# A change to a kernel

A Trainium2 kernel in Tile for eight cores. Each change is traced through the code before it is run; then its result is given, and at the end why.

## The inputs

From the reference program:

~~~python
D_MODEL = 1024
BATCH = 1
SEQ = 512
DEPTH = 1
HEAD_DIM = 64
N_HEADS_A = 8
N_HEADS_B = 8
WIDTH_A = N_HEADS_A * HEAD_DIM
WIDTH_B = N_HEADS_B * HEAD_DIM
ROPE_DIM = HEAD_DIM // 4
ROPE_THETA = 500000.0
IDX_HEADS = 8
IDX_DIM = 64
TOPK_MAX = 256
BLOCK_Q = 128
D_FF = 4 * D_MODEL
EPS = 1e-6
IN_SPLITS = (WIDTH_A, WIDTH_A, WIDTH_A,
             WIDTH_B, WIDTH_B, WIDTH_B,
             IDX_HEADS * IDX_DIM, IDX_DIM,
             IDX_HEADS,
             D_MODEL, D_MODEL)
IN_COLS = sum(IN_SPLITS)
kernel_name = "hybrid_dsa_stickbreaking_sqrelu_block"
_drawn_inputs = setup_float32
def setup_float32(seed: int = 0) -> dict:
    key = jax.random.key(0)
    ks = jax.random.split(key, 16)
    f32 = jnp.float32
    nrm = lambda k, shape, fan_in: jax.random.normal(k, shape, f32) * (fan_in ** -0.5)
    gain = lambda k: 1.0 + 0.05 * jax.random.normal(k, (DEPTH, D_MODEL), f32)
    return {
        "x": jax.random.normal(ks[0], (BATCH, SEQ, D_MODEL), f32),
        "c": jax.random.normal(ks[1], (BATCH, D_MODEL), f32),
        "w_ada": nrm(ks[2], (DEPTH, D_MODEL, 6 * D_MODEL), D_MODEL),
        "b_ada": 0.01 * jax.random.normal(ks[3], (DEPTH, 6 * D_MODEL), f32),
        "g_pre_mix": gain(ks[4]),
        "w_in": nrm(ks[5], (DEPTH, D_MODEL, IN_COLS), D_MODEL),
        "w_up_a": nrm(ks[6], (DEPTH, WIDTH_A, D_MODEL), WIDTH_A),
        "w_up_b": nrm(ks[7], (DEPTH, WIDTH_B, D_MODEL), WIDTH_B),
        "w_out": nrm(ks[8], (DEPTH, D_MODEL, D_MODEL), D_MODEL),
        "g_post_mix": gain(ks[9]),
        "g_pre_ffn": gain(ks[10]),
        "w_ff1": nrm(ks[11], (DEPTH, D_MODEL, D_FF), D_MODEL),
        "w_ff2": nrm(ks[12], (DEPTH, D_FF, D_MODEL), D_FF),
        "g_post_ffn": gain(ks[13]),
    }
def setup_float32(seed=0):
    import zlib
    import numpy as np
    out = dict(_drawn_inputs(seed))
    spreads = {}
    factors = {'b_ada': 2.92}
    for name, (base, spread) in spreads.items():
        noise = np.random.default_rng([zlib.crc32(name.encode()), seed]).standard_normal(out[name].shape)
        drawn = base * np.exp(spread * noise) if base else spread * noise
        out[name] = __import__('jax').numpy.asarray(drawn.astype(out[name].dtype))
    for name, factor in factors.items():
        out[name] = (out[name] * factor).astype(out[name].dtype)
    return out
def setup_inputs():
    return {k: jnp.asarray(v).astype(jnp.bfloat16) for k, v in setup_float32(0).items()}
~~~

## The kernel

This version passes the check below.

~~~python
import numpy as np
import ml_dtypes
import concourse.bass as bass
import concourse.tile as tile
from concourse import mybir
AF = mybir.ActivationFunctionType
OP = mybir.AluOpType
AX = mybir.AxisListType
BF = mybir.dt.bfloat16
F32 = mybir.dt.float32
RG = [list(range(8))]
EPS = 1e-6
NEG = -1e30
bf16 = ml_dtypes.bfloat16
def input_shard_spec():
    R = ("core_a", "core_b", "hbm")
    return {
        "c": (None, R),
        "w_ada": (None, R, None),
        "w_ff1": (None, None, R),
        "w_ff2": (None, R, None),
    }
def _tables():
    half = 8
    inv = 500000.0 ** (-np.arange(0, 16, 2, dtype=np.float64) / 16)
    ang = np.arange(512, dtype=np.float64)[:, None] * inv[None, :]
    cos, sin = np.cos(ang), np.sin(ang)
    cs = np.zeros((128, 512))
    cs[0:64] = 1.0
    cs[0:8] = cos.T
    cs[8:16] = cos.T
    cs[64:72] = -sin.T
    cs[72:80] = sin.T
    rows = np.concatenate([cos, cos, -sin, sin], axis=1).astype(np.float32)
    k = np.arange(512)
    cm = np.where(k[None, :] <= k[:, None], 0.0, NEG)
    p = np.arange(128)
    d0 = ((p[:, None] < 64) & (p[:, None] == p[None, :] % 64)).astype(np.float64)
    d1 = ((p[:, None] >= 64) & (p[:, None] - 64 == p[None, :] % 64)).astype(np.float64)
    ntri = -(p[:, None] >= p[None, :]).astype(np.float64)
    nones = -np.ones((128, 128))
    strict = np.where(p[None, :] > p[:, None], 0.0, NEG)
    pack = np.concatenate([np.eye(128), d0, d1, ntri, nones, strict], axis=1)
    return cs.astype(bf16), rows, cm.astype(bf16), pack.astype(bf16), (d0 + d1).astype(np.float32)
def kernel(tc, ins, outs):
    nc = tc.nc
    out = outs[0][0]
    cs_np, rows_np, cm_np, pack_np, dsum_np = _tables()
    cs_d = nc.inline_tensor(cs_np, name="tbl_cs")
    rows_d = nc.inline_tensor(rows_np, name="tbl_rows")
    cm_d = nc.inline_tensor(cm_np, name="tbl_cm")
    pack_d = nc.inline_tensor(pack_np, name="tbl_pack")
    dsum_d = nc.inline_tensor(dsum_np, name="tbl_dsum")
    x_d = ins["x"][0]
    win_d = ins["w_in"][0]
    ET = mybir.EngineType
    chain = []
    def dep(a, b, why):
        tc.add_manual_dep(
            a.ins, b.ins.name,
            mybir.DependencyInfo(mybir.DependencyClass.Sync, mybir.DependencyReason.DATA),
            reason=why,
        )
    def load(dst, src, after=None):
        i = nc.sync.dma_start(out=dst, in_=src)
        if after is not None:
            dep(i, after, "pace")
        if len(chain) >= 2:
            dep(i, chain[-2], "pace")
        chain.append(i)
        return i
    def coll(o, i, kind, pat, stream):
        with tc.collective(replica_groups=RG, shared_outs=[o], sems=1, stream=stream) as cc:
            (r,) = cc.sems
            n = cc.remote_dma_broadcast_einops(o, i, remote_sem=r, **{kind: pat})
            cc.wait_inc(r, n, acquire=[o])
    def kslices(src):
        return src.rearrange("(k p) c -> p k c", p=128)
    with tc.sbuf_pool(name="sb", bufs=1) as sb:
        cur_pool = [sb]
        def T(shape, dt, name, **kw):
            return cur_pool[0].tile(shape, dt, name=name, **kw)
        def M(shape, dt, name, **kw):
            return sb.tile(shape, dt, name=name, **kw)
        sb1_cm = tc.sbuf_pool(name="sb1", bufs=1)
        sb1 = sb1_cm.__enter__()
        nc.scalar.preload_act_table_set("natural_log_exp_and_others")
        pid = nc.sync.partition_id()
        r64 = pid * 64
        pidv = nc.vector.partition_id()
        craw = M([128, 1], BF, "craw")
        nc.scalar.dma_start(out=craw[:], in_=ins["c"][0].rearrange("(p o) -> p o", o=1))
        xt = [sb1.tile([128, 1024], BF, name=f"xt{i}") for i in range(4)]
        wadaA = sb1.tile([128, 2048], BF, name="wadaA")
        pack = M([128, 6, 128], BF, "pack")
        for i in range(3):
            nc.sync.dma_start(out=xt[i][:], in_=x_d[128 * i:128 * i + 128, :])
        nc.scalar.dma_start(out=pack[:], in_=pack_d[:, :].rearrange("p (a c) -> p a c", a=6))
        nc.sync.dma_start(out=wadaA[:], in_=ins["w_ada"][0][:, 0:2048])
        nc.sync.dma_start(out=xt[3][:], in_=x_d[384:512, :])
        ident, d0, d1, ntri, nones, strict = (pack[:, i, :] for i in range(6))
        vecr = M([128, 128], BF, "vecr")
        nc.vector.memset(vecr[:], 0.0)
        nc.gpsimd.dma_start(out=vecr[0:48, :], in_=ins["b_ada"][0].rearrange("(a c) -> a c", c=128))
        for i, nm in enumerate(("g_pre_mix", "g_post_mix", "g_pre_ffn", "g_post_ffn")):
            nc.gpsimd.dma_start(out=vecr[48 + 8 * i:56 + 8 * i, :], in_=ins[nm][0].rearrange("(a c) -> a c", c=128))
        wq = M([128, 8, 584], BF, "wq")
        def load_wq(i, after=None):
            return load(wq[:, 2 * i:2 * i + 2, :], kslices(win_d[256 * i:256 * i + 256, 3072:3656]), after)
        load_wq(0)
        cs = M([128, 512], BF, "cs")
        rows = M([64, 32], F32, "rows")
        cm = M([128, 256], BF, "cm")
        dsum = M([128, 128], F32, "dsum")
        eps = M([128, 1], F32, "eps")
        warm = M([128, 512], BF, "warm")
        neg1 = M([128, 1], F32, "neg1")
        nc.gpsimd.memset(warm[:], 0.0)
        nc.vector.memset(eps[:], EPS)
        nc.gpsimd.memset(neg1[:], -1.0)
        hT = M([128, 8, 512], BF, "hT")
        hTo = M([128, 8, 64], BF, "hTo")
        vecs = M([128, 80], F32, "vecs")
        modA = M([128, 16], F32, "modA")
        s1 = M([128, 8], F32, "s1")
        silu = M([128, 1], BF, "silu")
        with tc.psum_pool(name="p1", bufs=1) as p1, tc.manual_schedule(engines={ET.PE, ET.Activation, ET.DVE}):
            pwarm = p1.tile([128, 512], F32, name="pwarm")
            def dummy(n):
                for _ in range(n):
                    nc.tensor.matmul(pwarm[:], warm[:, 0:128], warm[:], start=True, stop=True)
            cden = M([128, 1], F32, "cden")
            nc.scalar.activation(cden[:], craw[:], AF.Exp, scale=-1.0)
            nc.vector.tensor_scalar(cden[:], cden[:], 1.0, None, op0=OP.add)
            nc.vector.reciprocal(cden[:], cden[:])
            nc.vector.tensor_tensor(silu[:], craw[:], cden[:], op=OP.mult)
            ss = M([128, 4], F32, "ss")
            nc.vector.memset(ss[:], 1.0)
            rstd = M([128, 4], F32, "rstd")
            junk = sb1.tile([128, 1024], BF, name="junk")
            junk2 = sb1.tile([128, 1024], BF, name="junk2")
            xn = [sb1.tile([128, 1024], BF, name=f"xn{i}") for i in range(4)]
            tpb = [p1.tile([128, 2, 512], BF, name=f"tpb{i}") for i in range(4)]
            pmod = p1.tile([128, 16], F32, name="pmod")
            pvec = p1.tile([128, 128], BF, name="pvec")
            pm = M([128, 16], F32, "pm")
            pmg = M([128, 8, 16], F32, "pmg")
            def sumsq(i):
                if i % 2 == 0:
                    nc.scalar.activation(junk[:], xt[i][:], AF.Square, accum_out=ss[:, i:i + 1])
                else:
                    nc.vector.scalar_tensor_tensor(junk2[:], xt[i][:], 1.0, xt[i][:], op0=OP.mult, op1=OP.mult, accum_out=ss[:, i:i + 1])
            def norm(i):
                nc.scalar.activation(rstd[:, i:i + 1], ss[:, i:i + 1], AF.Ln, scale=1.0 / 1024, bias=eps[:])
                nc.scalar.activation(rstd[:, i:i + 1], rstd[:, i:i + 1], AF.Exp, scale=-0.5)
                nc.vector.tensor_scalar(xn[i][:], xt[i][:], rstd[:, i:i + 1], None, op0=OP.mult)
            def xpose(i):
                for d in range(8):
                    nc.tensor.transpose(tpb[d // 2][:, d % 2, 128 * i:128 * i + 128], xn[i][:, 128 * d:128 * d + 128], ident)
            dummy(10)
            sumsq(0)
            sumsq(1)
            norm(0)
            sumsq(2)
            norm(1)
            xpose(0)
            nc.tensor.transpose(pvec[:], vecr[:], ident)
            for m in range(16):
                nc.tensor.matmul(pmod[:, m:m + 1], wadaA[:, 128 * m:128 * m + 128], silu[:], start=True, stop=True)
            nc.scalar.copy(pm[:], pmod[:])
            coll(pmg[:], pm[:], "repeat", "R p f -> S p R f", "mod")
            xpose(1)
            sumsq(3)
            norm(2)
            xpose(2)
            norm(3)
            xpose(3)
            dummy(3)
            nc.vector.tensor_copy(vecs[:], pvec[:, 0:80])
            red = nc.vector.tensor_reduce(modA[:], pmg[:].rearrange("p r f -> p f r"), axis=AX.X, op=OP.add)
            nc.vector.tensor_tensor(modA[:], modA[:], vecs[:, 0:16], op=OP.add)
            nc.vector.scalar_tensor_tensor(s1[:], modA[:, 8:16], 1.0, vecs[:, 48:56], op0=OP.add, op1=OP.mult)
            for b in range(4):
                for dd in range(2):
                    d = 2 * b + dd
                    if b % 2 == 0:
                        nc.scalar.activation(hT[:, d, :], tpb[b][:, dd, :], AF.Identity, scale=s1[:, d:d + 1], bias=modA[:, d:d + 1])
                    else:
                        nc.vector.tensor_scalar(hT[:, d, :], tpb[b][:, dd, :], s1[:, d:d + 1], modA[:, d:d + 1], op0=OP.mult, op1=OP.add)
            nc.vector.tensor_copy(hTo[:, 0:4, :], hT[:, 0:4, bass.ds(pidv * 64, 64)])
            nc.vector.tensor_copy(hTo[:, 4:8, :], hT[:, 4:8, bass.ds(pidv * 64, 64)])
        sb1_cm.__exit__(None, None, None)
        load_wq(1)
        load_wq(2, red)
        load_wq(3)
        nc.sync.dma_start(out=cs[:], in_=cs_d[:, :])
        nc.sync.dma_start(out=rows[:], in_=rows_d[bass.ds(r64, 64), :])
        wka = M([128, 8, 128], BF, "wka")
        load(wka[:, :, 0:64], kslices(win_d[:, bass.ds(r64 + 512, 64)]))
        for h in range(2):
            nc.sync.dma_start(out=cm[64 * h:64 * h + 64, :], in_=cm_d[bass.ds(r64, 64), 256 * h:256 * h + 256])
        wvv = M([128, 8, 128], BF, "wvv")
        load(wvv[:, :, 0:64], kslices(win_d[:, bass.ds(r64 + 1024, 64)]))
        load(wvv[:, :, 64:128], kslices(win_d[:, bass.ds(r64 + 2560, 64)]))
        wqkb = M([128, 8, 128], BF, "wqkb")
        load(wqkb[:, :, 0:64], kslices(win_d[:, bass.ds(r64 + 1536, 64)]))
        load(wqkb[:, :, 64:128], kslices(win_d[:, bass.ds(r64 + 2048, 64)]))
        wga = M([128, 8, 128], BF, "wga")
        load(wga[:], kslices(win_d[:, bass.ds(pid * 128 + 3656, 128)]))
        wgb = M([128, 8, 128], BF, "wgb")
        load(wgb[:], kslices(win_d[:, bass.ds(pid * 128 + 4680, 128)]))
        wqa = M([128, 8, 512], BF, "wqa")
        for i in range(2):
            load(wqa[:, 4 * i:4 * i + 4, :], kslices(win_d[512 * i:512 * i + 512, 0:512]))
        wupb = M([64, 8, 1024], BF, "wupb")
        for i in range(2):
            load(wupb[:, 4 * i:4 * i + 4, :], ins["w_up_b"][0][256 * i:256 * i + 256, :].rearrange("(k p) c -> p k c", p=64))
        wadaB = M([128, 4096], BF, "wadaB")
        for i in range(2):
            load(wadaB[:, 2048 * i:2048 * i + 2048], ins["w_ada"][0][:, 2048 + 2048 * i:4096 + 2048 * i])
        nc.sync.dma_start(out=dsum[:], in_=dsum_d[:, :])
        wupa = M([128, 4, 1024], BF, "wupa")
        for i in range(2):
            load(wupa[:, 2 * i:2 * i + 2, :], kslices(ins["w_up_a"][0][256 * i:256 * i + 256, :]))
        wout = M([128, 8, 1024], BF, "wout")
        for i in range(4):
            load(wout[:, 2 * i:2 * i + 2, :], kslices(ins["w_out"][0][256 * i:256 * i + 256, :]))
        xr = M([128, 512], BF, "xr")
        for h in range(2):
            load(xr[64 * h:64 * h + 64, :], x_d[bass.ds(r64, 64), 512 * h:512 * h + 512])
        wf1 = M([128, 8, 512], BF, "wf1")
        for i in range(2):
            load(wf1[:, 4 * i:4 * i + 4, :], kslices(ins["w_ff1"][0][512 * i:512 * i + 512, :]))
        wf2 = M([128, 4, 1024], BF, "wf2")
        for i in range(2):
            load(wf2[:, 2 * i:2 * i + 2, :], kslices(ins["w_ff2"][0][256 * i:256 * i + 256, :]))
        sb2_cm = tc.sbuf_pool(name="sb2", bufs=1, reuse_waits="tile")
        cur_pool[0] = sb2_cm.__enter__()
        p2_cm = tc.psum_pool(name="p2", bufs=1, reuse_waits="tile")
        p2 = p2_cm.__enter__()
        def bank(tag, bufs, dt=F32):
            return p2.tile([128, 512 if dt == F32 else 1024], dt, name="bank" + tag + ("b" if dt == BF else ""), tag=tag, bufs=bufs)
        W_ = lambda dt=F32: bank("w", 3, dt)
        Z_ = lambda: bank("z", 4)
        A_ = lambda: bank("a", 1)
        ms = tc.manual_schedule(engines={ET.PE, ET.Activation, ET.DVE, ET.Pool})
        ms.__enter__()
        def proj(dst, w, n=8):
            for k in range(8):
                nc.tensor.matmul(dst, w[:, k, :], hT[:, k, :], start=(k == 0), stop=(k == 7))
        wki = T([128, 8, 128], BF, "wki")
        nc.gpsimd.memset(wki[:, :, 80:128], 0.0)
        nc.gpsimd.memset(wka[:, :, 80:128], 0.0)
        for a, b in ((0, 4), (4, 8)):
            nc.gpsimd.tensor_copy(wki[:, a:b, 0:64], wq[:, a:b, 512:576])
            nc.gpsimd.tensor_copy(wki[:, a:b, 64:72], wq[:, a:b, 520:528])
            nc.gpsimd.tensor_copy(wki[:, a:b, 72:80], wq[:, a:b, 512:520])
        nc.gpsimd.tensor_copy(wka[:, :, 64:72], wka[:, :, 8:16])
        nc.gpsimd.tensor_copy(wka[:, :, 72:80], wka[:, :, 0:8])
        def q_matmul(w):
            pq = W_()
            for k in range(8):
                nc.tensor.matmul(pq[0:64, :], hTo[:, k, :], w[:, k, 0:512], start=(k == 0), stop=(k == 7))
            return pq
        def rope(q, src, eng, name):
            cosb = rows[:, 0:16].unsqueeze(1).to_broadcast([64, 8, 16])
            t1 = T([64, 8, 16], F32, name + "_t1")
            t2 = T([64, 8, 16], F32, name + "_t2")
            eng.tensor_tensor(t1[:], src[:, :, 0:16], cosb, op=OP.mult)
            eng.tensor_tensor(t2[:, :, 0:8], src[:, :, 8:16], rows[:, 16:24].unsqueeze(1).to_broadcast([64, 8, 8]), op=OP.mult)
            eng.tensor_tensor(t2[:, :, 8:16], src[:, :, 0:8], rows[:, 24:32].unsqueeze(1).to_broadcast([64, 8, 8]), op=OP.mult)
            for e in range(2):
                eng.tensor_tensor(q[:, :, e, 0:16], t1[:], t2[:], op=OP.add)
        def q_transpose(q):
            pt = W_(BF)
            for h in range(8):
                nc.tensor.transpose(pt[:, 64 * h:64 * h + 64], q[:, h, :, :].rearrange("p e d -> p (e d)"), ident[0:64, 0:64])
            return pt
        pk = W_()
        proj(pk[:], wki)
        kki = T([128, 512], BF, "kki")
        nc.vector.tensor_tensor(kki[:], pk[:], cs[:], op=OP.mult)
        pw = W_()
        for k in range(8):
            for e in range(2):
                nc.tensor.matmul(pw[64 * e:64 * e + 64, 0:8], hTo[:, k, :], wq[:, k, 576:584], start=(k == 0), stop=(k == 7), skip_group_check=True)
        wsc = T([128, 8], F32, "wsc")
        nc.scalar.copy(wsc[:], pw[:, 0:8])
        pq = q_matmul(wq)
        dgw = T([128, 4, 128], BF, "dgw")
        for h in range(4):
            nc.vector.tensor_scalar(dgw[:, h, :], ident, wsc[:, 4 + h:5 + h], None, op0=OP.mult)
        qi = T([64, 8, 2, 64], BF, "qi")
        pv = pq[0:64, :].rearrange("p (h d) -> p h d", h=8)
        rope(qi, pv, nc.vector, "qi")
        nc.scalar.activation(qi[:, :, :, 16:64], pv[:, :, 16:64].unsqueeze(2).to_broadcast([64, 8, 2, 48]), AF.Copy)
        pka = W_()
        proj(pka[:], wka)
        pt = q_transpose(qi)
        qdi = T([128, 8, 64], BF, "qdi")
        nc.vector.tensor_copy(qdi[:].rearrange("p h r -> p (h r)"), pt[:, 0:512])
        rel = T([128, 8, 256], BF, "rel")
        kka = T([128, 512], BF, "kka")
        pss = []
        for g in (2, 0, 3, 1):
            ps = Z_()
            for hh in range(2):
                h = 2 * g + hh
                nc.tensor.matmul(ps[0:64, 256 * hh:256 * hh + 256], qdi[:, h, :], kki[:, 0:256], start=True, stop=True, skip_group_check=True)
                nc.tensor.matmul(ps[64:128, 256 * hh:256 * hh + 256], qdi[:, h, :], kki[:, 256:512], start=True, stop=True, skip_group_check=True)
            pss.append((g, ps))
        for g, ps in pss:
            if g >= 2:
                nc.scalar.activation(rel[:, 2 * g:2 * g + 2, :].rearrange("p a b -> p (a b)"), ps[:], AF.Relu)
            else:
                for hh in range(2):
                    h = 2 * g + hh
                    nc.vector.tensor_scalar(rel[:, h, :], ps[:, 256 * hh:256 * hh + 256], 0.0, wsc[:, h:h + 1], op0=OP.max, op1=OP.mult)
        pacc = A_()
        nc.tensor.matmul(pacc[:, 0:256], ident, cm[:], start=True, stop=False)
        order = (4, 5, 0, 1, 6, 7, 2, 3)
        for h in order:
            nc.tensor.matmul(pacc[:, 0:256], dgw[:, h - 4, :] if h >= 4 else ident, rel[:, h, :], start=False, stop=(h == order[-1]))
        S0 = T([128, 256], F32, "S0")
        nc.vector.tensor_copy(S0[:], pacc[:, 0:256])
        nc.vector.tensor_tensor(kka[:], pka[:], cs[:], op=OP.mult)
        SA = T([128, 256], F32, "SA")
        SB = T([128, 256], F32, "SB")
        L = T([128, 128], F32, "L")
        cur, nxt = S0, SA
        for i in range(16):
            nc.vector.max(out=L[:, 8 * i:8 * i + 8], in_=cur[:])
            if i < 15:
                nc.vector.match_replace(out=nxt[:], in_to_replace=L[:, 8 * i:8 * i + 8], in_values=cur[:], imm_value=-3e38)
                cur, nxt = nxt, (SB if nxt is SA else SA)
        kkg = T([128, 8, 512], BF, "kkg")
        coll(kkg[:], kka[:], "repeat", "R p f -> S p R f", "ka")
        va = T([128, 4, 64], BF, "va")
        vb = T([128, 4, 64], BF, "vb")
        pvv = W_()
        for t in range(4):
            for k in range(8):
                nc.tensor.matmul(pvv[:, 128 * t:128 * t + 128], hT[:, k, 128 * t:128 * t + 128], wvv[:, k, :], start=(k == 0), stop=(k == 7))
        pvw = pvv[:].rearrange("p (t c) -> p t c", t=4)
        nc.scalar.copy(va[:], pvw[:, :, 0:64])
        nc.scalar.copy(vb[:], pvw[:, :, 64:128])
        vag = T([128, 8, 4, 64], BF, "vag")
        coll(vag[:], va[:], "repeat", "R p t c -> S p R t c", "va")
        pqk = W_()
        proj(pqk[:], wqkb)
        qb = T([64, 512], BF, "qb")
        kb = T([64, 512], BF, "kb")
        nc.scalar.activation(qb[:], pqk[0:64, :], AF.Copy, scale=0.125)
        nc.scalar.copy(kb[:], pqk[64:128, :])
        pz = [None] * 4
        sp = [None] * 4
        att = [None] * 4
        for j in range(3, -1, -1):
            W = 512 - 128 * j
            pz[j] = Z_()
            nc.tensor.matmul(pz[j][:, 0:W], kb[:, 128 * j:128 * j + 128], qb[:, 128 * j:512], start=True, stop=False, skip_group_check=True)
            nc.tensor.matmul(pz[j][:, 0:128], ident, strict, start=False, stop=True, skip_group_check=True)
        pg = []
        eg = T([128, 2, 512], F32, "eg")
        sg = T([128, 2, 512], BF, "sg")
        for w in (wga, wgb):
            t = W_()
            proj(t[:], w)
            pg.append(t)
        zs = {}
        zc = {}
        for j in range(3, -1, -1):
            W = 512 - 128 * j
            zs[j] = T([128, W], F32, f"zs{j}")
            zc[j] = T([128, W], F32, f"zc{j}")
            sp[j] = T([128, W], BF, f"sp{j}")
            nc.scalar.activation(zc[j][:], pz[j][:, 0:W], AF.Abs)
            nc.scalar.activation(zs[j][:], pz[j][:, 0:W], AF.Relu)
            nc.scalar.activation(zc[j][:], zc[j][:], AF.Exp, scale=-1.0)
            nc.scalar.activation(zc[j][:], zc[j][:], AF.Ln, bias=1.0)
            nc.gpsimd.tensor_tensor(sp[j][:], zc[j][:], zs[j][:], op=OP.add)
        for g in range(2):
            nc.scalar.activation(eg[:, g, :], pg[g][:], AF.Exp, scale=-1.0)
        pqa = q_matmul(wqa)
        qa = T([64, 8, 2, 64], BF, "qa")
        qaf = T([64, 8, 64], F32, "qaf")
        nc.scalar.activation(qaf[:].rearrange("p h d -> p (h d)"), pqa[0:64, :], AF.Copy, scale=0.125)
        rope(qa, qaf, nc.gpsimd, "qa")
        for e in range(2):
            nc.gpsimd.tensor_copy(qa[:, :, e, 16:64], qaf[:, :, 16:64])
        for j in range(3, -1, -1):
            W = 512 - 128 * j
            nc.tensor.matmul(pz[j][:, 0:W], ntri, sp[j][:], start=False, stop=(j == 3), skip_group_check=True)
            for jj in range(j + 1, 4):
                o_ = 128 * (jj - j)
                nc.tensor.matmul(pz[j][:, o_:W], nones, sp[jj][:], start=False, stop=(jj == 3), skip_group_check=True)
            att[j] = T([128, W], BF, f"att{j}")
            nc.scalar.activation(att[j][:], pz[j][:, 0:W], AF.Exp)
        pta = q_transpose(qa)
        qda = T([128, 8, 64], BF, "qda")
        nc.scalar.copy(qda[:].rearrange("p h r -> p (h r)"), pta[:, 0:512])
        pob = A_()
        for j in range(4):
            nc.tensor.matmul(pob[0:64, 128 * j:512], vb[:, j, :], att[j][:], start=(j == 0), stop=(j == 3), skip_group_check=True)
        ob = T([64, 512], BF, "ob")
        nc.scalar.copy(ob[:], pob[0:64, :])
        obg = T([64, 8, 64], BF, "obg")
        coll(obg[:], ob[:].rearrange("p (s f) -> p s f", s=8), "rearrange", "R p S f -> S p R f", "ob")
        nc.gpsimd.tensor_scalar(eg[:], eg[:], 1.0, None, op0=OP.add)
        nc.gpsimd.tensor_tensor(sg[:], eg[:], neg1[:].unsqueeze(1).to_broadcast([128, 2, 512]), op=OP.pow)
        gg = M([128, 8, 2, 64], BF, "gg")
        coll(gg[:], sg[:], "rearrange", "R p g (S f) -> S p R g f", "gg")
        pmB = W_()
        for m in range(32):
            nc.tensor.matmul(pmB[:, m:m + 1], wadaB[:, 128 * m:128 * m + 128], silu[:], start=True, stop=True)
        pmb = T([128, 32], F32, "pmb")
        nc.scalar.copy(pmb[:], pmB[:, 0:32])
        pmbg = T([128, 8, 32], F32, "pmbg")
        coll(pmbg[:], pmb[:], "repeat", "R p f -> S p R f", "mod")
        modB = M([128, 32], F32, "modB")
        r4 = T([128, 4, 32], F32, "r4")
        nc.gpsimd.tensor_tensor(r4[:], pmbg[:, 0:4, :], pmbg[:, 4:8, :], op=OP.add)
        nc.gpsimd.tensor_tensor(r4[:, 0:2, :], r4[:, 0:2, :], r4[:, 2:4, :], op=OP.add)
        nc.gpsimd.tensor_tensor(modB[:], r4[:, 0, :], r4[:, 1, :], op=OP.add)
        nc.gpsimd.tensor_tensor(modB[:], modB[:], vecs[:, 16:48], op=OP.add)
        s2 = M([128, 8], F32, "s2")
        nc.gpsimd.tensor_scalar(s2[:], modB[:, 16:24], 1.0, None, op0=OP.add)
        nc.gpsimd.tensor_tensor(s2[:], s2[:], vecs[:, 64:72], op=OP.mult)
        gcol = M([128, 16], BF, "gcol")
        nc.gpsimd.tensor_tensor(gcol[:, 0:8], modB[:, 0:8], vecs[:, 56:64], op=OP.mult)
        nc.gpsimd.tensor_tensor(gcol[:, 8:16], modB[:, 24:32], vecs[:, 72:80], op=OP.mult)
        pyb = A_()
        for ct in range(8):
            for h in range(8):
                nc.tensor.matmul(pyb[:, 64 * ct:64 * ct + 64], wupb[:, h, 128 * ct:128 * ct + 128], obg[:, h, :], start=(h == 0), stop=(h == 7))
        G = []
        for q in range(2):
            pgm = W_()
            for h in range(2):
                for j in range(4):
                    cc = 8 * q + 4 * h + j
                    nc.tensor.matmul(pgm[64 * h:64 * h + 64, 128 * j:128 * j + 128], gcol[:, cc:cc + 1].to_broadcast([128, 64]), ident, start=True, stop=True)
            Gt = M([128, 512], F32, f"G{q}")
            nc.scalar.copy(Gt[:], pgm[:])
            G.append(Gt)
        pl = []
        for t in range(4):
            p_ = Z_()
            for e in range(2):
                nc.tensor.matmul(p_[64 * e:64 * e + 64, :], qda[:, 2 * t + e, :], kkg[:, 2 * t + e, :], start=True, stop=False, skip_group_check=True)
            pl.append(p_)
        Lsw = T([128, 128], F32, "Lsw")
        nc.scalar.copy(Lsw[0:64, :], L[64:128, :])
        nc.scalar.copy(Lsw[64:128, :], L[0:64, :])
        Lm = T([128, 128], F32, "Lm")
        nc.vector.scalar_tensor_tensor(Lm[:], L[:], -9e29, Lsw[:, ::-1], op0=OP.max, op1=OP.max)
        thr = T([128, 1], F32, "thr")
        nc.vector.tensor_reduce(thr[:], Lm[:], axis=AX.X, op=OP.min)
        mb = T([128, 256], BF, "mb")
        nc.vector.tensor_scalar(mb[:], S0[:], thr[:], NEG, op0=OP.is_lt, op1=OP.mult)
        oT = M([128, 4, 64], BF, "oT")
        tb = M([128, 8, 64], F32, "tb")
        for t in range(4):
            nc.tensor.matmul(pl[t][:, 0:256], d0, mb[:], start=False, stop=False, skip_group_check=True)
            nc.tensor.matmul(pl[t][:, 256:512], d1, mb[:], start=False, stop=True, skip_group_check=True)
        nmx, p, sm, dg, pT = ([None] * 4 for _ in range(5))
        def soft(t):
            nmx[t] = T([128, 1], F32, f"nmx{t}")
            nc.vector.tensor_reduce(nmx[t][:], pl[t][:], axis=AX.X, op=OP.max, negate=True)
            p[t] = T([128, 512], BF, f"p{t}")
            sm[t] = T([128, 1], F32, f"sm{t}")
            nc.scalar.activation(p[t][:], pl[t][:], AF.Exp, bias=nmx[t][:], accum_out=sm[t][:])
        def back(t):
            nc.vector.reciprocal(sm[t][:], sm[t][:])
            dg[t] = T([128, 128], BF, f"dg{t}")
            nc.vector.tensor_scalar(dg[t][:], ident, sm[t][:], None, op0=OP.mult)
            ptp = W_()
            for kt in range(4):
                nc.tensor.matmul(ptp[:, 128 * kt:128 * kt + 128], p[t][:, 128 * kt:128 * kt + 128], dg[t][:], start=True, stop=True)
            return ptp
        def pv_evac(t, ptp):
            pT[t] = T([128, 4, 128], BF, f"pT{t}")
            if t in (0, 1):
                nc.scalar.copy(pT[t][:].rearrange("p a b -> p (a b)"), ptp[:])
            else:
                nc.vector.tensor_copy(pT[t][:].rearrange("p a b -> p (a b)"), ptp[:])
        def pv_mm(t, po):
            for e in range(2):
                for kt in range(4):
                    nc.tensor.matmul(po[64 * e:64 * e + 64, 64 * t:64 * t + 64], vag[:, 2 * t + e, kt, :], pT[t][:, kt, 64 * e:64 * e + 64], start=(kt == 0), stop=(kt == 3), skip_group_check=True)
        soft(0)
        soft(1)
        b0 = back(0)
        soft(2)
        b1 = back(1)
        pv_evac(0, b0)
        soft(3)
        b2 = back(2)
        pv_evac(1, b1)
        b3 = back(3)
        pv_evac(2, b2)
        nc.vector.tensor_tensor(tb[:], pyb[:].rearrange("p (c r) -> p c r", c=8), gg[:, :, 1, :], op=OP.mult)
        pv_evac(3, b3)
        po = A_()
        for t in range(4):
            pv_mm(t, po)
        nc.vector.tensor_copy(oT[:].rearrange("p a b -> p (a b)"), po[:, 0:256])
        pya = W_()
        for ct in range(8):
            for t in range(4):
                nc.tensor.matmul(pya[:, 64 * ct:64 * ct + 64], wupa[:, t, 128 * ct:128 * ct + 128], oT[:, t, :], start=(t == 0), stop=(t == 3))
        ta = M([128, 8, 64], F32, "ta")
        mT = M([128, 8, 64], BF, "mT")
        nc.vector.tensor_tensor(ta[:], pya[:].rearrange("p (c r) -> p c r", c=8), gg[:, :, 0, :], op=OP.mult)
        nc.vector.tensor_tensor(mT[:], ta[:], tb[:], op=OP.add)
        ms.__exit__(None, None, None)
        p2_cm.__exit__(None, None, None)
        sb2_cm.__exit__(None, None, None)
        sb3_cm = tc.sbuf_pool(name="sb3", bufs=1, reuse_waits="tile")
        cur_pool[0] = sb3_cm.__enter__()
        p3_cm = tc.psum_pool(name="p3", bufs=1, reuse_waits="tile")
        p2 = p3_cm.__enter__()
        ms = tc.manual_schedule(engines={ET.PE, ET.Activation, ET.DVE, ET.Pool})
        ms.__enter__()
        py = bank("y", 1)
        for k in range(8):
            for h in range(2):
                nc.tensor.matmul(py[64 * h:64 * h + 64, :], mT[:, k, :], wout[:, k, 512 * h:512 * h + 512], start=(k == 0), stop=(k == 7), skip_group_check=True)
        sq = T([128, 512], BF, "sq")
        def row_rstd(src, name):
            a = T([128, 1], F32, name + "_ss")
            nc.scalar.activation(sq[:], src, AF.Square, accum_out=a[:])
            pb = bank("s", 1)
            nc.tensor.matmul(pb[:, 0:1], dsum[:], a[:], start=True, stop=True)
            r = T([128, 1], F32, name + "_r")
            nc.scalar.activation(r[:], pb[:, 0:1], AF.Ln, scale=1.0 / 1024, bias=eps[:])
            nc.scalar.activation(r[:], r[:], AF.Exp, scale=-0.5)
            return r
        r1 = row_rstd(py[:], "n1")
        x1 = T([128, 512], F32, "x1")
        nc.vector.scalar_tensor_tensor(x1[:], py[:], r1[:], G[0][:], op0=OP.mult, op1=OP.mult)
        nc.vector.tensor_tensor(x1[:], x1[:], xr[:], op=OP.add)
        r2 = row_rstd(x1[:], "n2")
        hn = T([128, 512], BF, "hn")
        nc.vector.tensor_scalar(hn[:], x1[:], r2[:], None, op0=OP.mult)
        h2 = T([128, 8, 64], BF, "h2")
        pth = [bank("t", 2, BF) for _ in range(2)]
        for j in range(4):
            nc.tensor.transpose(pth[j % 2][:, 128 * (j // 2):128 * (j // 2) + 128], hn[:, 128 * j:128 * j + 128], ident)
        for j in range(4):
            for h in range(2):
                dt = 4 * h + j
                src = pth[j % 2][:, 128 * (j // 2) + 64 * h:128 * (j // 2) + 64 * h + 64]
                if j % 2 == 0:
                    nc.vector.tensor_scalar(h2[:, dt, :], src, s2[:, dt:dt + 1], modB[:, 8 + dt:9 + dt], op0=OP.mult, op1=OP.add)
                else:
                    nc.scalar.activation(h2[:, dt, :], src, AF.Identity, scale=s2[:, dt:dt + 1], bias=modB[:, 8 + dt:9 + dt])
        hg = T([128, 8, 8, 64], BF, "hg")
        coll(hg[:], h2[:], "repeat", "R p t f -> S p R t f", "h2")
        u2 = T([128, 4, 512], BF, "u2")
        ur = T([128, 4, 512], BF, "ur")
        for c in range(4):
            pu = bank("u", 3)
            for k in range(8):
                nc.tensor.matmul(pu[:], wf1[:, k, 128 * c:128 * c + 128], hg[:, :, k, :], start=(k == 0), stop=(k == 7))
            nc.scalar.activation(ur[:, c, :], pu[:], AF.Relu)
            nc.vector.tensor_tensor(u2[:, c, :], ur[:, c, :], ur[:, c, :], op=OP.mult)
        zr = []
        for j in range(4):
            zsend = T([128, 2, 512], BF, f"zsend{j}")
            for h in range(2):
                dt = 4 * h + j
                pzz = bank("u", 3)
                for c in range(4):
                    nc.tensor.matmul(pzz[:], wf2[:, c, 128 * dt:128 * dt + 128], u2[:, c, :], start=(c == 0), stop=(c == 3))
                if h == 0:
                    nc.scalar.copy(zsend[:, h, :], pzz[:])
                else:
                    nc.vector.tensor_copy(zsend[:, h, :], pzz[:])
            z = T([128, 8, 2, 64], BF, f"zr{j}")
            coll(z[:], zsend[:], "rearrange", "R p t (S f) -> S p R t f", f"z{j}")
            zr.append(z)
        pf = bank("y", 1)
        for j in range(4):
            for r in range(8):
                nc.tensor.matmul(pf[:, 128 * j:128 * j + 128], zr[j][:, r, :, :], ident, start=(r == 0), stop=(r == 7))
        r3 = row_rstd(pf[:], "n3")
        yf = T([128, 512], F32, "yf")
        nc.vector.scalar_tensor_tensor(yf[:], pf[:], r3[:], G[1][:], op0=OP.mult, op1=OP.mult)
        ob16 = T([128, 512], BF, "ob16")
        nc.vector.tensor_tensor(ob16[:], yf[:], x1[:], op=OP.add)
        og = T([128, 8, 512], BF, "og")
        coll(og[:], ob16[:], "repeat", "R p f -> S p R f", "og")
        ms.__exit__(None, None, None)
        for h in range(2):
            eng = nc.sync if h == 0 else nc.scalar
            eng.dma_start(out=out[:, 512 * h:512 * h + 512].rearrange("(r p) c -> p r c", p=64), in_=og[64 * h:64 * h + 64, :, :])
        p3_cm.__exit__(None, None, None)
        sb3_cm.__exit__(None, None, None)
~~~

## The check

Each version is built for the chip and then run in the instruction-level simulator with its race detector on. The run must end, and the outputs must be finite and agree with the reference within bounds. A version can fail by a data race, a semaphore race, a deadlock, NaN or inf, wrong values, a read of memory that it has not written, or a refusal by the build. The simulator fills memory that was never written with NaN and refuses most reads of bytes that still belong to an earlier tile. Tile gives a tile its slot at its first write; tiles of one tag take their slots in the order in which the code first writes them, while other ready work may be reordered; a deadlock over slots is found when the kernel is built. The race detector takes semaphore waits and drains, with what follows from them, as order. Queue order serves between TensorE's matmuls and transposes, except in the row-tile case below; on another engine it does not order a compute instruction's write after an earlier compute instruction's read, whatever the distance. It also counts as data races, when nothing orders them, two engines on one PSUM bank and 32-partition quadrant, reads included; two matmuls from different row tiles of one tiling mode into one bank and quadrant; and two Pool instructions in which different Q7 cores both read or both write the same 16 partitions, the cores being counted from each operand's start partition. A wait on an engine's compute instruction covers its earlier compute instructions. Most reads of SBUF or PSUM bytes last written under another tensor's name are refused, padding included.

## Change 1, to the kernel above

~~~diff
--- before.py
+++ after.py
@@ -328,11 +328,18 @@
         SB = T([128, 256], F32, "SB")
         L = T([128, 128], F32, "L")
         cur, nxt = S0, SA
-        for i in range(16):
-            nc.vector.max(out=L[:, 8 * i:8 * i + 8], in_=cur[:])
-            if i < 15:
-                nc.vector.match_replace(out=nxt[:], in_to_replace=L[:, 8 * i:8 * i + 8], in_values=cur[:], imm_value=-3e38)
-                cur, nxt = nxt, (SB if nxt is SA else SA)
+        def rounds(lo, hi, fill=None):
+            nonlocal cur, nxt
+            for i in range(lo, hi):
+                nc.vector.max(out=L[:, 8 * i:8 * i + 8], in_=cur[:])
+                if fill:
+                    fill(2 * (i - lo))
+                if i < 15:
+                    nc.vector.match_replace(out=nxt[:], in_to_replace=L[:, 8 * i:8 * i + 8], in_values=cur[:], imm_value=-3e38)
+                    cur, nxt = nxt, (SB if nxt is SA else SA)
+                if fill:
+                    fill(2 * (i - lo) + 1)
+        rounds(0, 8)
         kkg = T([128, 8, 512], BF, "kkg")
         coll(kkg[:], kka[:], "repeat", "R p f -> S p R f", "ka")
         va = T([128, 4, 64], BF, "va")
@@ -346,6 +353,20 @@
         nc.scalar.copy(vb[:], pvw[:, :, 64:128])
         vag = T([128, 8, 4, 64], BF, "vag")
         coll(vag[:], va[:], "repeat", "R p t c -> S p R t c", "va")
+        pg = []
+        eg = T([128, 2, 512], F32, "eg")
+        sg = T([128, 2, 512], BF, "sg")
+        for w in (wga, wgb):
+            t = W_()
+            proj(t[:], w)
+            pg.append(t)
+        for g in range(2):
+            nc.scalar.activation(eg[:, g, :], pg[g][:], AF.Exp, scale=-1.0)
+            nc.gpsimd.tensor_scalar(eg[:, g, :], eg[:, g, :], 1.0, None, op0=OP.add)
+        def recip(i):
+            g, o_ = i // 8, 64 * (i % 8)
+            nc.vector.reciprocal(sg[:, g, o_:o_ + 64], eg[:, g, o_:o_ + 64])
+        rounds(8, 16, recip)
         pqk = W_()
         proj(pqk[:], wqkb)
         qb = T([64, 512], BF, "qb")
@@ -360,13 +381,6 @@
             pz[j] = Z_()
             nc.tensor.matmul(pz[j][:, 0:W], kb[:, 128 * j:128 * j + 128], qb[:, 128 * j:512], start=True, stop=False, skip_group_check=True)
             nc.tensor.matmul(pz[j][:, 0:128], ident, strict, start=False, stop=True, skip_group_check=True)
-        pg = []
-        eg = T([128, 2, 512], F32, "eg")
-        sg = T([128, 2, 512], BF, "sg")
-        for w in (wga, wgb):
-            t = W_()
-            proj(t[:], w)
-            pg.append(t)
         zs = {}
         zc = {}
         for j in range(3, -1, -1):
@@ -379,8 +393,6 @@
             nc.scalar.activation(zc[j][:], zc[j][:], AF.Exp, scale=-1.0)
             nc.scalar.activation(zc[j][:], zc[j][:], AF.Ln, bias=1.0)
             nc.gpsimd.tensor_tensor(sp[j][:], zc[j][:], zs[j][:], op=OP.add)
-        for g in range(2):
-            nc.scalar.activation(eg[:, g, :], pg[g][:], AF.Exp, scale=-1.0)
         pqa = q_matmul(wqa)
         qa = T([64, 8, 2, 64], BF, "qa")
         qaf = T([64, 8, 64], F32, "qaf")
@@ -406,8 +418,6 @@
         nc.scalar.copy(ob[:], pob[0:64, :])
         obg = T([64, 8, 64], BF, "obg")
         coll(obg[:], ob[:].rearrange("p (s f) -> p s f", s=8), "rearrange", "R p S f -> S p R f", "ob")
-        nc.gpsimd.tensor_scalar(eg[:], eg[:], 1.0, None, op0=OP.add)
-        nc.gpsimd.tensor_tensor(sg[:], eg[:], neg1[:].unsqueeze(1).to_broadcast([128, 2, 512]), op=OP.pow)
         gg = M([128, 8, 2, 64], BF, "gg")
         coll(gg[:], sg[:], "rearrange", "R p g (S f) -> S p R g f", "gg")
         pmB = W_()
~~~

### Trace

1. Hunks in order.
 - Hunk 1: the 16-trip selection loop becomes `rounds(lo, hi, fill=None)`. `rounds(0, 8)` is called in its place. Buffers: S0, SA, SB, L.
 - Hunk 2: after the "va" collective, the gate projections (two `W_()` banks, tag w, bufs 3), the `AF.Exp` into eg, a per-g Pool add of 1, `recip` and `rounds(8, 16, recip)` are placed. Buffers: eg, sg.
 - Hunk 3: the old gate projections, which followed pz, are removed.
 - Hunk 4: the old Exp pair, which followed the sp loop, is removed.
 - Hunk 5: the Pool add over all of eg and the `OP.pow` into sg are removed. The coll "gg" stays where it was.

2. Does the Python run? `cur, nxt = S0, SA` binds both names in `kernel`, so `nonlocal cur, nxt` is legal. `SB` and `SA` are read as closure names. `recip` makes `g` and `o_` local. The gate loops reassign `g`, `w` and `t`, and every later use of `t` starts with its own `for t` or with a parameter. The names hold.

3. Is the selection still the same sequence?
 - Trip i=0: max(S0) goes to L[:, 0:8], match_replace writes SA, and cur=SA, nxt=SB.
 - Trip i=1: max(SA) goes to L[:, 8:16], match_replace writes SB, and cur=SB, nxt=SA.
 - Trip i=7 writes SB (odd i writes SB), leaving cur=SB, nxt=SA. `nonlocal` keeps that state.
 - Trip i=8: max(SB) goes to L[:, 64:72], fill(0), match_replace SB to SA, fill(1).
 - Trip i=15: max goes to L[:, 120:128], fill(14), no replace, fill(15).
 L receives all 128 columns, and S0 is never overwritten, so the later `mb` read of S0 stays valid.

4. Does the reciprocal between max and match_replace disturb engine state? The Trainium skill says that match-replace is a pair of MATCH_VALUE_LOAD and MATCH_REPLACE_8, and both come from the single `match_replace` call, whose `in_to_replace=L[...]` names its values. The filler falls outside that call, so the pair stays adjacent in the `manual_schedule` order on DVE. No flop state has to survive the filler.

5. Does the filler leave a DVE write-after-read open? Take i=10, which writes SA. Its last readers are max(9) and match_replace(9). match_replace(10) reads L from max(10), and max(10) reads SB from match_replace(9). Both are true data dependencies that Tile turns into waits, and a wait on an engine's compute instruction covers its earlier compute instructions. The order of SA's write after its readers follows from that chain, with or without a reciprocal in it.

6. Is sg complete before coll "gg" reads it? `g, o_ = i // 8, 64 * (i % 8)`. fill(0) gives g=0, columns 0:64. fill(7) gives g=0, 448:512. fill(8) gives g=1, 0:64. fill(15) gives g=1, 448:512. `2 * (i - lo)` and `+ 1` over i=8..15 produce 0 to 15 once each. All 2×512 columns are written under the name sg, and `coll(gg[:], sg[:], ...)` is traced later, so its dependency is now on DVE rather than Pool.

7. Who writes eg before the reciprocals? For g=0, ACT Exp writes eg[:,0,:], then Pool adds 1 in place. For g=1 the same happens on the other row. `recip` is traced after both. The order ACT to Pool to DVE is a read-after-write chain on the same tile, which Tile tracks. The two Pool adds touch disjoint columns, and each Pool operand starts at partition 0, so core k serves the same 16 partitions in both. No two different cores meet on one group.

8. Is each operand legal? The Pool add reads and writes SBUF only. The reciprocal takes fp32 SBUF in and gives bf16 SBUF out, elementwise. It is not an accumulation, so the low-precision check named in the task has no accumulator to object to. The Trainium skill describes Reciprocal as a DVE operation with fp32 internal compute, and converts on write elsewhere; a bf16 output is not listed as forbidden for it. A small chance of a builder objection remains, because no printed line uses reciprocal with a bf16 output.

9. Do the tag-w slots deadlock? The first-write order is now pk, pw, pq, pka, pt, pvv, pg0, pg1, pqk, pqa, pta, pmB.
 - pka takes pk's slot after the kki multiply. pt takes pw's after the wsc copy. pvv takes pq's after rope and the qi copy.
 - pg0 takes pt's slot, released by the qdi copy, which precedes `rounds(0, 8)` on DVE.
 - pg1 takes pka's slot, released by `nc.vector.tensor_tensor(kka[:], pka[:], ...)`, also earlier on DVE.
 - pqk takes pvv's after the va and vb copies. pqa takes pg0's after Exp g=0, and pta takes pg1's after Exp g=1.
 Every release stands earlier on its engine than anything that waits for the new tenant.

10. Is there a cycle between engine queues? DVE at fill(0) waits for Pool add 0, which waits for ACT Exp 0, which waits for PE pg0, which waits for the qdi copy on DVE. The qdi copy lies before the rounds, so the chain goes backwards in DVE order. ACT runs va, vb, Exp 0, Exp 1, qb, kb; PE runs pvv, pg0, pg1, pqk in matching order. Pool's next work after the adds is sp[3], which needs zc and zs from ACT and nothing from the second half of the rounds. Collectives "ka" and "va" need kka and va, both before the new waits, on every core. The bodies behind `tc.collective` are not printed, but no send now depends on a later step. No cycle appears.

11. PSUM sharing: pg0 and pg1 are read by ACT in their own banks while PE writes pvv's successor in another slot. The first matmul of each `proj` has `start=True`, so pka's or pt's old bits are cleared over the whole bank × quadrants. pt was bf16 of 1024 elements, the same 2 KiB, and nothing reads it after the qdi copy. pz still takes tag z, behind the rel evacuations, and those are untouched.

12. Space and removed blocks: eg and sg keep their shapes and names, one slot each, and no tile is added, so the pool total stays. neg1 is now written and never read, just as junk's main output is. The removed pow carried the only neg1 read, and no other line relied on it as a wait.

13. Values: sg is 1/(1+exp(-g)) rounded to bf16, as with pow of -1. The denominator is at least 1, so no zero is divided. With `h` normalised and weights scaled by fan-in, exp(-g) stays small enough for fp32.

14. Weighing: no fault closed against the code. The riskiest new access is DVE reading eg slices right after Pool's in-place add. It is closed by the dependency from `nc.gpsimd.tensor_scalar(eg[:, g, :], ...)`, traced before `rounds(8, 16, recip)`. The remaining doubt is the unprinted collective internals and the builder's view of a bf16 reciprocal. The forecast is that this version passes.

Verdict before the run: it passes the check (chance of passing: 85 in 100).

### Result

The version was refused by the build.

~~~text
ValueError: Not accumulating in float32! This might be a precision bug. Fix or silence `with nc.allow_low_precision(reason=...):`
~~~

## Trying a fix

The build says `Not accumulating in float32!` and names no line or tile. Change 1 adds one instruction kind that the passing kernel lacked: `nc.vector.reciprocal` from fp32 `eg` into `sg`, which is declared `BF`. The other reciprocals write `cden` and `sm[t]`, both `F32`, and built before. So the refusal most likely comes from `recip`, whose first call is `fill(0)` in `rounds(8, 16, recip)`. Step 8 names that doubt but sets it aside for want of an accumulator; the builder evidently looks at the output dtype. This repair gives each reciprocal an fp32 output and still delivers bf16 to the collective "gg". `eg` is fp32 and is not read after this, so the reciprocal can work in place there. One Pool `tensor_copy` before `gg`, where the old pow stood, then rounds into `sg`. No other reciprocal writes bf16.

~~~diff
--- before.py
+++ after.py
@@ -366,5 +366,5 @@
         def recip(i):
             g, o_ = i // 8, 64 * (i % 8)
-            nc.vector.reciprocal(sg[:, g, o_:o_ + 64], eg[:, g, o_:o_ + 64])
+            nc.vector.reciprocal(eg[:, g, o_:o_ + 64], eg[:, g, o_:o_ + 64])
         rounds(8, 16, recip)
         pqk = W_()
@@ -419,4 +419,5 @@
         obg = T([64, 8, 64], BF, "obg")
         coll(obg[:], ob[:].rearrange("p (s f) -> p s f", s=8), "rearrange", "R p S f -> S p R f", "ob")
+        nc.gpsimd.tensor_copy(sg[:], eg[:])
         gg = M([128, 8, 2, 64], BF, "gg")
         coll(gg[:], sg[:], "rearrange", "R p g (S f) -> S p R g f", "gg")
~~~

All reciprocals now write fp32, in place as `cden` already does, so the refusal should go. The Pool copy waits for all 16 DVE slices, which wait only for the earlier Pool adds, so no queue cycle arises. Both its operands start at partition 0, and no tile or byte is added. `sg` is still rounded once. The remaining risk is a fault in the moved projections or the interleaved rounds that the refusal hid. Chance of passing: 88 in 100.

The patched version passed the check.

The run confirms that the bf16 output of `recip` caused the refusal, and shows no second fault; the patched version was not run on a chip. The two edits were tested only together. The patch cures the fault for the check. The bf16 rounding leaves the DVE fillers: "gg" waits again for a Pool instruction, queued behind Pool's `sp` and `qa` work. "which wait only for the earlier Pool adds" is false: the slices also queue behind DVE's `max` and `match_replace`. No printed line needs the same mend.

## Why change 1 failed

The rule comes from the message and the run: the builder refuses a `nc.vector.reciprocal` whose output is bf16, unless low precision is allowed explicitly, and accepts it with an fp32 output. It applies this although a reciprocal sums nothing. Before the change `sg` was bf16 too, but it came from a Pool `tensor_tensor` with `OP.pow`, which the builder accepted.

On a chip. The build refuses this version, so no program exists and nothing reaches a chip.

The trace in hindsight. Step 8 went wrong. It raised the right question and closed it with "It is not an accumulation, so the low-precision check named in the task has no accumulator to object to" and "a bf16 output is not listed as forbidden for it". The first assumes that the builder's check follows its wording; the second closes on the absence of a rule.

The printed code held a warning: no passing reciprocal has a bf16 output. Step 8 noticed this, yet step 14 said "no fault closed against the code" and kept the point only as a remaining doubt.

Steps 3 and 6 recount correctly. Step 9 leaves out the seven tag-w tiles after `pmB`: two `pgm`, four `ptp` and `pya`. The change does not touch their lines. The trace named no second fault, and the patched version's pass shows none.

To carry over. When a change moves an operation to another instruction, compare the new call's output dtype with every passing use of that same instruction. A `nc.vector.reciprocal` straight into a bf16 tile is refused unless low precision is allowed explicitly, even though it accumulates nothing; an fp32 output followed by a copy to bf16 builds.
